# A change to a kernel

A Trainium2 kernel in raw Bass. Each change is traced through the code before it is run; then its result is given, and at the end why.

## The inputs

From the reference program:

~~~python
D_MODEL = 2048
BATCH = 1
SEQ = 256
DEPTH = 2
MIX_WIDTH = 2048
CONV_WIDTH = 1024
CONV_KERNEL = 31
MOBA_HEADS = 8
MOBA_HEAD_DIM = 128
MOBA_WIDTH = MOBA_HEADS * MOBA_HEAD_DIM
MOBA_BLOCK = 256
MOBA_TOPK = 3
MOBA_QCHUNK = 32
EVEN_IN = 3 * CONV_WIDTH + 4 * MOBA_WIDTH
DSA_HEADS = 16
DSA_HEAD_DIM = 128
DSA_WIDTH = DSA_HEADS * DSA_HEAD_DIM
Q_LORA = 512
KV_LORA = 256
IDX_HEADS = 16
IDX_DIM = 64
DSA_TOPK_MAX = 256
DSA_QCHUNK = 128
ODD_IN = Q_LORA + KV_LORA + IDX_DIM + IDX_HEADS + DSA_WIDTH
N_EVEN = (DEPTH + 1) // 2
N_ODD = DEPTH // 2
EPS = 1e-6
DEPTH_2 = 1
CHUNK = 64
GDN_HEAD_DIM = 128
GDN_WIDTH = D_MODEL // 2
GDN_HEADS = GDN_WIDTH // GDN_HEAD_DIM
SC_WIDTH = D_MODEL - GDN_WIDTH
GDN_CONV = 4
SC_CONV = 3
FFN_CONV = 3
N_MEM = 256
XATTN_HEADS = 4
XATTN_HEAD_DIM = D_MODEL // XATTN_HEADS
D_FF = ((8 * D_MODEL // 3 + 255) // 256) * 256
N_MIX_IN = 4 * GDN_WIDTH + 2 * GDN_HEADS + 3 * SC_WIDTH
_drawn_inputs = setup_inputs
def setup_inputs(seed=0):
    out = dict(first_inputs(seed))
    for name, value in second_inputs(seed + 1).items():
        if name != "x":
            out[name + "_2"] = value
    return out
def setup_inputs(seed=0):
    import zlib
    import numpy as np
    out = dict(_drawn_inputs(seed))
    spreads = {}
    factors = {'even_norm': 7.387,
     'even_b_glu': 8.0,
     'even_b_dw': 5.939,
     'even_conv_ln_g': 8.0,
     'even_conv_ln_b': 8.0,
     'even_b_pw': 6.928,
     'odd_norm': 4.069,
     'odd_q_norm': 5.566,
     'odd_kv_norm': 8.0,
     'odd_ik_ln_g': 5.506,
     'odd_ik_ln_b': 6.53,
     'mix_norm_2': 3.703,
     'gdn_out_norm_2': 34.821,
     'xattn_norm_2': 8.0,
     'mem_norm_2': 8.0,
     'ffn_norm_2': 21.149,
     'final_norm_2': 7.853}
    for name, (base, spread) in spreads.items():
        noise = np.random.default_rng([zlib.crc32(name.encode()), seed]).standard_normal(out[name].shape)
        drawn = base * np.exp(spread * noise) if base else spread * noise
        out[name] = jnp.asarray(drawn.astype(out[name].dtype))
    for name, factor in factors.items():
        out[name] = (out[name] * factor).astype(out[name].dtype)
    return out
~~~

## The kernel

This version passes the check below. Parts that the changes do not touch are left out, as marked.

~~~python
from contextlib import ExitStack, contextmanager
import numpy as np
import concourse.bass as bass
from concourse import mybir
F32 = mybir.dt.float32
F32R = mybir.dt.float32r
ACT = mybir.ActivationFunctionType
ALU = mybir.AluOpType
AX_X = mybir.AxisListType.X
P = 128
T = 256
TT = T // P
D = 2048
# ... lines 14 to 19 left out
HEADS = 8
MOBA_SCALE = DSA_SCALE = 128 ** -0.5
TAKEN = -3.0e38
DSA_HEADS = 16
# ... lines 24 to 28 left out
CHUNK = 64
# ... lines 30 to 32 left out
XT = D // XH // P
D_FF = 5632
FT = D_FF // P
A_ODD, A_X = HEADS, HEADS + DSA_HEADS
FFN_PARTS = [(0, 16), (16, 16), (32, 12)]
WIDE = 4 * P
V_AHEAD = 7
NORMS = ("even_norm", "odd_norm", "mix_norm", "x_norm", "mem_norm", "ffn_norm")
# ... lines 41 to 47 left out
    def __init__(self, name, units, kt, staged=False, wide=False):
        self.name, self.units, self.kt, self.staged, self.wide = name, units, kt, staged, wide
# ... lines 50 to 69 left out
        g.n0, g.s0, g.c0, g.d0, g.f0, g.w0 = n, st, c, paired, f, w
# ... lines 71 to 82 left out
        self.eng, self.sem, self.n, self.reg = eng, sem, 0, None
# ... lines 84 to 91 left out
        n0 = self.n
# ... lines 93 to 116 left out
        for name, src in table:
# ... lines 118 to 123 left out
class Steps:
    def __init__(self):
        self.count, self.place, self.order = {}, {}, []
# ... lines 127 to 138 left out
        both, first, second = (0, 1), (0,), (1,)
# ... lines 140 to 176 left out
        self.place[name, key] = (eng, self.count[eng])
        self.order.append((eng, name, key))
    def of(self, eng, first=0):
        return [(name, key) for e, name, key in self.order if e == eng][first:]
def build(nc, a, out):
    S = segments()
# ... lines 183 to 186 left out
    def place(name, shape, dt=F32, off=None):
        size = int(np.prod(shape[1:])) * (2 if dt == mybir.dt.bfloat16 else 4)
        if off is None:
            off, at[0] = at[0], (at[0] + size + 31) // 32 * 32
        assert base + off + size <= nc.sbuf_usable_end, (name, base + off + size - nc.sbuf_usable_end)
        return nc.alloc_sbuf_tensor_at(name, shape, dt, offset=base + off)
    KB = 1024
# ... lines 194 to 205 left out
    H_OFF = at[0]
    h_cat = place("h_cat", [P, KT, 2, T], F32R)
    h_hi, h_lo = h_cat[:, :, 0, :], h_cat[:, :, 1, :]
    stage = place("stage", [P, STG, PAD + T])
    prm = place("prm", [P, TABLES * P])
    ident = place("ident", [P, P])
# ... lines 212 to 217 left out
    tok_rstd = place("tok_rstd", [P, TT])
# ... lines 219 to 223 left out
    SCR = at[0]
    at[0] += 8 * KB + 256
    AR = at[0]
    xs = place("xs", [P, 2, TT, WIDE], off=SCR)
# ... lines 228 to 231 left out
    qe = place("qe", [P, HEADS, T], off=AR + 8 * KB)
# ... lines 233 to 236 left out
    bg = place("bg", [P, HEADS, T], off=AR + 32 * KB)
# ... lines 238 to 242 left out
    gate = place("gate", [P, DSA_HEADS, T], off=AR)
    qo = place("qo", [P, DSA_HEADS, T], off=AR + 16 * KB)
    ckv = place("ckv", [P, CKT, T], off=AR + 32 * KB)
    cq = place("cq", [P, QT, T], off=AR + 36 * KB)
    dbias = place("dbias", [P, TT, T], off=AR + 36 * KB)
    ik = place("ik", [P, T], off=AR + 40 * KB)
    iw = psq
# ... lines 250 to 256 stand in the diff
    cq_cat = place("cq_cat", [P, QT, 2, T], F32R, off=AR + 16 * KB)
    cq_hi, cq_lo = cq_cat[:, :, 0, :], cq_cat[:, :, 1, :]
    iq = place("iq", [P, 8, T], off=AR + 24 * KB)
    relu = place("relu", [P, 2, TT, T], off=SCR)
    isum = place("isum", [P, TT, T], off=SCR + 4 * KB)
    iwork = place("iwork", [P, TT, T], off=SCR + 6 * KB)
# ... lines 263 to 313 left out
    def p_slot(a_):
        return (a_ - A_ODD) % 3 if A_ODD <= a_ < A_X else a_ % 2
    def p_tile(a_):
        return p_third[:] if p_slot(a_) == 2 else pe_p[:, p_slot(a_)]
    ps = [nc.alloc_psum_tensor(f"ps{i}", [P, 512], F32) for i in range(8)]
    acc = ps[0:ACC]
# ... lines 320 to 327 stand in the diff
             "idx_ready", "relu_ready", "idx_added", "top_ready", "ql_ready", "ql_drained", "vd_ready", "vd_drained",
             "qkv_silu", "masks_ready", "state_zero", "gdn_pe", "gdn_act", "gdn_dve", "gdn_loaded",
             "mem_loaded", "mem_scaled", "ffn_silu", "ffn_prod", "act_ready",
             "act_chain", "dve_chain", "pool_chain"]
    sem = {n: nc.alloc_semaphore(n) for n in names}
# ... lines 333 to 345 left out
    H_GROUPS = {"conv": 0, "qe": 2, "ya": 4, "cq": 6, "cq_again": 7, "gate": 8, "gdn": 12, "xattn": 16}
# ... lines 347 to 349 left out
    def gate_tile(k):
        cat, first = gate_group(k // 4)
# ... lines 352 to 359 left out
    def emptied(g, units, add=0):
# ... lines 361 to 363 left out
    def gated_tile(g, jj):
        to, first = {"e_gt": (sig, 0), "e_gt1": (sig, 4), "e_bgate": (bg, 0), "e_agate": (ag, 0), "o_gate0": (gate, 0), "o_gate1": (gate, 8),
# ... lines 366 to 369 left out
    def chunk_src(g, c, k):
# ... lines 371 to 384 left out
        if g.name in start:
            w, col = start[g.name]
# ... lines 387 to 397 left out
    def wide_src(g, i, b):
# ... lines 399 to 401 left out
        w, col, t0 = where[g.name]
# ... lines 403 to 416 left out
    def load_rows(eng, row, loaded_):
        t, r, name, src = row
# ... lines 419 to 470 left out
    def _(pool):
# ... lines 472 to 483 left out
        for half in range(2):
# ... lines 485 to 500 left out
            load_uv(h)
        for s in range(DSA_HEADS - UKS):
# ... lines 503 to 509 stand in the diff
            v = mat[m][:, cols]
            if len(pattern) == 2:
# ... lines 512 to 514 left out
        first, second, both = slice(0, CHUNK), slice(CHUNK, P), slice(0, P)
# ... lines 516 to 535 left out
        pool.wait_ge(sem["h_ready"], H_GROUPS["gdn"] + 4)
# ... lines 537 to 554 left out
        pool.dma_start(gain_out[:], a["final_norm_2"].unsqueeze(0).to_broadcast([P, D])).then_inc(sem["gain_out_loaded"], 16)
# ... lines 556 to 563 left out
    assert S["x_out"].w0 % 2 == 0
    K_FIRST = S["g_out"].k0
    TURNS = {k: ((ps[6], ps[7], ps[2], ps[3]), 0, False) for k in (0, 1, 2, 5)}
    TURNS[4] = ((ps[0], ps[1], ps[6], ps[7]), K_FIRST, True)
# ... lines 568 to 573 stand in the diff
    def turned_tiles(norm, p):
        return (p + TURNS[norm][1] // 2) % 8
    PRM_BANK = 4
# ... lines 577 to 583 left out
    def _(pe):
        mm = nc.tensor.matmul
        def unit(g, j, n, i=None, rhs=None, tiles_ready=None, norm=None, read=None):
            slot, m = n % WHL, width(g, j)
            k0 = n if i is None else n + WHL * i
            pe.wait_ge(*((sem["first_lo"], 1) if i is None and n == 0 else (sem["lo_ready"], k0 + 1)))
            if i is not None:
                pe.wait_ge(*emptied(g, n - g.n0 - ACC + 1, WHL * i))
            elif g.f0 + j >= ACC:
                before, at = seg_of_narrow[g.f0 + j - ACC]
                pe.wait_ge(*emptied(before, at + 1))
            cat = h_cat if rhs is None else rhs
            o = bank(g, n)
            for step in range(g.kt):
                k = step
# ... lines 599 to 605 stand in the diff
                        pe.wait_ge(sem["lo_ready"], 1)
                first, end = step == 0, step == g.kt - 1
                if g.paired:
                    mm(o[:, 0:2 * T], whi[slot][:, k, :], flat(cat[:, k]), start=first, stop=False)
                    ins = mm(o[:, T:2 * T], wlo[slot][:, k, :], cat[:, k, 0, :], start=False, stop=end)
                else:
# ... lines 612 to 618 stand in the diff
            ins.then_inc(sem["acc_ready"], 1)
        def seg(name, tiles_ready=None, rhs=None, also=None, norm=None, read=None):
            g = S[name]
            straight = g.units % 4 != 0 or g.name == "o_small" or also
            for j in range(g.units if straight else 4):
                unit(g, j, g.n0 + j, None, rhs, tiles_ready if j == 0 else None, norm if j == 0 else None,
# ... lines 625 to 631 left out
        def wide_unit(g, j, cat, tiles_ready, act0, parts=range(TT), tile=None):
# ... lines 633 to 635 left out
            for t in parts:
# ... lines 637 to 639 left out
                for kk in range(g.kq):
                    step = q * g.kq + kk
                    k = (step + g.k0) % g.kt
                    if c == 0 and t == 0:
                        if tiles_ready is not None and step % 4 == 0:
                            pe.wait_ge(sem["h_ready"], tiles_ready + step // 4 + 1)
                        if act0 is not None and k % 2 == 0:
                            pe.wait_ge(sem["act_ready"], act0 + k // 2 + 1)
                    first, end = step == 0, step == g.kt - 1
                    hi, lo = quarter(whi[slot], g, kk), quarter(wlo[slot], g, kk)
# ... lines 650 to 653 left out
                if q == 3 and t == 0:
                    ins.then_inc(sem["row_ready"], 1)
            if t == TT - 1:
                ins.then_inc(sem["acc_ready"], 1)
        def wide_seg(name, cat=None, tiles_ready=None, act0=None, first=0, norm=None, rows_apart=False, tile=None):
            g = S[name]
            if rows_apart:
                for j in range(first, g.units - 4):
# ... lines 662 to 667 stand in the diff
                wide_unit(g, j, h_cat if cat is None else cat, tiles_ready, act0, tile=tile)
                if norm is not None and j >= 12:
                    turn(norm, 2 * (j - 12))
                    turn(norm, 2 * (j - 12) + 1)
        def turn(norm, p):
            n = 8 * norm_at[norm] + p
            b, o = turned_tiles(norm, p), turn_bank(norm, p)
            c, half = b // 2, b % 2
            if norm == 4:
                pe.wait_ge(sem["mem_scaled"], 2)
            else:
                pe.wait_ge(sem["scaled_dve"], 4 * scaled_at[norm] + c + 1)
                pe.wait_ge(sem["scaled_act"], 4 * scaled_at[norm] + c + 1)
            if p >= 4:
                pe.wait_ge(sem["ht_ready"], n - 3)
            for kk in range(2):
                k = 2 * b + kk
                for t in range(TT):
# ... lines 686 to 712 stand in the diff
        def turn_rows(t, o):
            r = COL["rows", t]
            return nc.tensor.transpose(o[:, 0:r], rows[0:r, t, :], ident[0:r, 0:r])
# ... lines 716 to 723 left out
        nc.tensor.transpose(ps[1][:, 0:GAIN], rows[0:GAIN, 0, :], ident[0:GAIN, 0:GAIN]).then_inc(sem["rows_turned"], 1)
# ... lines 725 to 749 left out
        def e_heads_beside(u0):
            def also(j):
                u_ = u0 + j
                if u_ == 1:
                    pe.wait_ge(sem["quarter_clear"], 1)
# ... lines 755 to 761 left out
                if 4 <= u_ < 4 + HEADS:
                    h = u_ - 4
                    pe.wait_ge(sem["pt_ready"], h + 1)
                    if h >= 2:
                        pe.wait_ge(sem["o_drained"], h - 1)
                    e_values(h, h).then_inc(sem["o_ready"], 1)
                if u_ == 10:
                    pe.wait_ge(sem["conv_total"], 1)
                    pe.wait_ge(sem["masked"], HEADS - 1)
                    mm(ps[2][:, 0:T], ones[:], xsq[:], start=True, stop=True).then_inc(sem["conv_mean"], 1)
                if u_ == 12:
                    pe.wait_ge(sem["conv_total"], 2)
                    pe.wait_ge(sem["masked"], HEADS)
                    mm(ps[3][:, 0:T], ones[:], xsq[:], start=True, stop=True).then_inc(sem["conv_var"], 1)
            return also
# ... lines 777 to 783 stand in the diff
            if j == 0:
                pe.wait_ge(sem["cq_sq"], 1)
# ... lines 786 to 831 left out
        for s in range(DSA_HEADS + 4):
# ... lines 833 to 865 left out
            if 4 <= s:
# ... lines 867 to 869 left out
                pe.wait_ge(sem["o_drained"], a_ - 1)
# ... lines 871 to 874 left out
            if s + V_AHEAD < DSA_HEADS:
                values(s + V_AHEAD)
            if s == DSA_HEADS:
# ... lines 878 to 884 stand in the diff
        A, B, C = (lambda hh: ps[2 + hh]), (lambda hh: ps[4 + hh]), (lambda hh: ps[6 + hh])
        def four(o, lhs, rhs, hh=None):
# ... lines 887 to 889 left out
        def turn4(o, src):
# ... lines 891 to 1039 left out
        pe.wait_ge(sem["ht_ready"], 8 * norm_at[4] + 6)
        seg("x_k", norm=4)
        wide_seg("x_v", norm=3)
        pe.wait_ge(sem["ht_ready"], 8 * norm_at[3] + 6)
# ... lines 1044 to 1074 left out
        def head_values(h):
            a_ = A_X + h
            pe.wait_ge(sem["pt_ready"], a_ + 1)
            pe.wait_ge(sem["o_drained"], a_)
            x_values(h, a_).then_inc(sem["o_ready"], 1)
        def heads_beside(j):
            for h in range(XH - 1):
                if j == XT * h + 4:
                    if h == 0:
                        pe.wait_ge(sem["emptied"], 2 * (S["x_v"].w0 + 4))
# ... lines 1085 to 1089 left out
        seg("x_q", norm=3, also=heads_beside, read="tiles_read")
        x_out = S["x_out"]
        pe.wait_ge(sem["masked"], A_X + 3)
        wide_unit(x_out, 0, h_cat, H_GROUPS["xattn"], None)
        head_scores(3)
# ... lines 1095 to 1101 stand in the diff
            wide_seg(f"f_down{p}", cat=act_cat, act0=BODY0[p], rows_apart=p == 2)
    @block.scalar
    def _(act):
        af = nc.scalar.activation
# ... lines 1106 to 1109 left out
        st = {"split": 1, "drained": 0, "squared": 0}
        def split(g, j, n, i=None):
            slot, m, kn = n % WHL, width(g, j), (n if i is None else n + 4 * i)
            c = g.c0 + (n - g.n0) // g.per_chunk
            act.wait_ge(loaded[c % RING], 16 * loads_to[c] + (0 if i is None else 16 * i))
            if i is not None or n >= WHL:
                act.wait_ge(sem["acc_ready"], kn - WHL + 1)
            if g.wide:
                size = g.kq * WIDE
                u0 = ((n - g.n0) % 2) * size
                af(flat(whi[slot])[:, 0:size], flat(ring[c % RING])[:, u0:u0 + size], ACT.Copy).then_inc(sem["hi_ready"], 1)
                return
            u0 = ((n - g.n0) % g.per_chunk) * P
            af(whi[slot][:, 0:g.kt, 0:m], chunk(c % RING, g)[:, :, u0:u0 + m], ACT.Copy).then_inc(sem["hi_ready"], 1)
        def drain(g, n, i=None):
# ... lines 1125 to 1129 left out
            src = bank(g, n)[:, T:2 * T] if g.paired else bank(g, n)[:, 0:T]
            at_j = bass.ds(jj, 1)
            if g.gated:
                if g.name == "e_bgate":
                    act.wait_ge(sem["conv_tap"], 2 * TAPS * (j // 2 + 1))
                ins = af(gated_tile(g, jj), src, ACT.Copy)
            elif g.staged:
                s, ks = g.s0 + j, g.s0 + j + (0 if i is None else 4 * i)
                act.wait_ge(sem["posted"], ks - STG + 1)
                ins = af(stage[:, s % STG, PAD:PAD + T], src, ACT.Copy)
            elif g.name in ("e_k", "e_q"):
# ... lines 1141 to 1147 stand in the diff
                elif j < QT + CKT:
                    ins = af(ckv[:, j - QT, :], src, ACT.Copy)
                elif j == 6:
                    ins = af(ik[:], src, ACT.Copy)
# ... lines 1152 to 1167 left out
            ins.then_inc(sem["drained"], 1)
# ... lines 1169 to 1182 left out
        def col(name, j=0):
            return prm[:, bass.ds(j + COL[name], 1)]
        def split_to(n1):
            for n in range(st["split"], n1):
                g, j = seg_of_unit[n]
                split(g, j, n)
            st["split"] = max(st["split"], n1)
# ... lines 1190 to 1222 left out
                act.wait_ge(sem["row_ready"], g.w0 + c + 1)
# ... lines 1224 to 1243 left out
        def wide_seg(name, beside):
            g = S[name]
            for j in range(g.units):
                split_to(g.n0 + j + 1)
                drain_to(g.n0 + j + 1 - LAG)
                if j >= 7 and j % 4 == 3:
                    beside(j // 4 - 1)
        def table_for_roots():
            af(root[:, 0, :], root[:, 0, :], ACT.Sqrt)
        def deviation(count, which=0):
            act.wait_ge(sem["totalled"], count)
            af(root[:, which, :], root[:, which, :], ACT.Sqrt, bias=eps[:], scale=1.0 / D).then_inc(sem["std_ready"], 1)
        def scaled(k, source, c, count=1):
            if c >= 2:
                act.wait_ge(sem["turned"], 8 * norm_at[k] + 2 * c - 2)
            af(xs[:, c % 2, 1, :], source, ACT.Copy, scale=tok_rstd[:, 1:2]).then_inc(sem["scaled_act"], count)
        def row_of(source, c):
            return source[:, 1, c * WIDE:(c + 1) * WIDE]
        def square_row(g, t):
            act.wait_ge(sem["emptied"], 2 * (g.w0 + 3) + t + 1)
            square(x[:, t, 3 * WIDE:], 0, t, 3)
# ... lines 1265 to 1285 stand in the diff
        def hi(k, p):
            act.wait_ge(sem["turned"], 8 * norm_at[k] + p + 1)
            b = turned_tiles(k, p)
            for kk in range(2):
                ins = af(h_hi[:, 2 * b + kk, :], turn_bank(k, p)[:, kk * T:(kk + 1) * T], ACT.Copy,
                         scale=col(NORMS[k], 2 * b + kk))
            ins.then_inc(sem["ht_hi"], 1)
# ... lines 1293 to 1307 left out
        def h_round(group0, groups, source, ready, tile0=0):
            for q in range(groups):
                ready(q)
                af(h_hi[:, tile0 + 4 * q:tile0 + 4 * q + 4], source(q), ACT.Copy).then_inc(sem["hhi_ready"], 1)
# ... lines 1312 to 1329 left out
        wide_seg("e_v", v_drain)
        section("e_bgate", 3)
        v_drain(1)
        def exp_step(a_):
            act.wait_ge(sem["max_ready"], a_ + 1)
            for qt in range(TT):
                v, k = p_tile(a_)[:, qt, :], p_slot(a_)
                ins = af(v, v, ACT.Exp, bias=small[:, k, qt:qt + 1], accum_out=small[:, k, 2 + qt:3 + qt])
            ins.then_inc(sem["exp_done"], 1)
        def pt_step(a_, pt, src, used, h):
            act.wait_ge(sem["pt_turned"], a_ + 1)
            if h >= 2:
                act.wait_ge(used, h - 1)
            af(pt[:, a_ % 2].rearrange("p a t -> p (a t)"), src[:], ACT.Copy).then_inc(sem["pt_ready"], 1)
# ... lines 1344 to 1354 stand in the diff
                    af(csq[:], conv[:], ACT.Square).then_inc(sem["conv_sq"], 1)
                if u_ == 15:
                    act.wait_ge(sem["conv_var"], 1)
                    af(rstd[:], ps[3][:, 0:T], ACT.Sqrt, bias=eps[:], scale=1.0 / CW).then_inc(sem["conv_std"], 1)
# ... lines 1359 to 1361 left out
        agate, pw, e_out = S["e_agate"], S["e_pw"], S["e_out"]
        split_to(pw.n0 + 1)
        drain_to(agate.n0 + 6)
        act.wait_ge(sem["conv_normed"], 1)
        for c in range(CT):
            af(conv[:, c, :], conv[:, c, :], ACT.Silu, bias=col("cln_b", c), scale=col("cln_g", c)).then_inc(sem["conv_silu"], 1)
        drain_to(agate.n0 + 7)
        functions_to("e_agate", 6)
        def conv_round(q):
            act.wait_ge(sem["agate_read"], q + 1)
            h_round(H_GROUPS["conv"] + q, 1, lambda _: conv[:, 4 * q:4 * q + 4],
                    lambda _: act.wait_ge(sem["conv_silu"], 4 * q + 4), 4 * q)
        def qe_round(q):
            if q == 0:
                act.wait_ge(sem["acc_ready"], agate.n0 + 8)
                act.wait_ge(sem["o_drained"], HEADS)
# ... lines 1378 to 1413 left out
                af(cq_hi[:], cq[:], ACT.Copy).then_inc(sem["hhi_ready"], 1)
# ... lines 1415 to 1429 left out
        act.wait_ge(sem["tiles_read"], 1)
# ... lines 1431 to 1444 left out
        def gate_round(q):
            act.wait_ge(sem["o_drained"], A_ODD + 4 * q + 4)
# ... lines 1447 to 1450 left out
            cat, first = gate_group(q)
            af(cat[:, first:first + 4, 0], gate[:, 4 * q:4 * q + 4], ACT.Copy).then_inc(sem["hhi_ready"], 1)
        for s in range(DSA_HEADS + 3):
            if s < DSA_HEADS:
                act.wait_ge(sem["ql_ready"], s + 1)
                if s >= 2:
                    act.wait_ge(sem["scores_ready"], A_ODD + s - 1)
                af(qlat[:, s % 2].rearrange("p a t -> p (a t)"), ql_bank(s)[:], ACT.Copy).then_inc(sem["ql_drained"], 1)
            if 1 <= s <= DSA_HEADS:
                exp_step(A_ODD + s - 1)
            if 3 <= s:
                pt_step(A_ODD + s - 3, pe_pt, ps[4], sem["o_ready"], A_ODD + s - 3)
# ... lines 1463 to 1472 left out
        wide_seg("o_out", mix_squares)
        drain_to(S["g_qkv"].n0)
        table_for_roots()
        square_row(S["o_out"], 0)
        act.wait_ge(sem["gained"], 7)
# ... lines 1478 to 1484 stand in the diff
        root_of(1, "totalled", 3, "std_ready")
        root_of(1, "totalled", 4, "std_ready", 1)
        halved_rows(2, 4, S["o_out"], [row_of(x, c) for c in range(3)] + [last_row])
# ... lines 1488 to 1579 left out
            af(h_hi[:, CT + 4 * q:CT + 4 * q + 4], ysc[:, 4 * q:4 * q + 4], ACT.Copy).then_inc(sem["hhi_ready"], 1)
# ... lines 1581 to 1593 left out
            af(h_hi[:, 4 * q:4 * q + 4], qkv[:, 4 * q:4 * q + 4], ACT.Copy).then_inc(sem["hhi_ready"], 1)
# ... lines 1595 to 1643 left out
                act.wait_ge(sem["tiles_read"], 3 + q + 1)
            else:
                act.wait_ge(sem["acc_ready"], S["x_q"].n0 + 16)
            act.wait_ge(sem["o_drained"], A_X + q + 1)
            af(h_hi[:, 4 * q:4 * q + 4], xk[:, 4 * q:4 * q + 4], ACT.Copy).then_inc(sem["hhi_ready"], 1)
# ... lines 1649 to 1697 left out
    def _(dve):
        ch = Chain(dve, sem["dve_chain"])
        tt, stt = nc.vector.tensor_tensor, nc.vector.scalar_tensor_tensor
        st = {"split": 1, "posted": 0}
        def col(name, j=0):
            return prm[:, bass.ds(j + COL[name], 1)]
# ... lines 1704 to 1731 left out
        def post(g, n, i=None):
# ... lines 1733 to 1736 left out
            at_j = bass.ds(jj % (2 * XT) if g.name == "x_q" else jj, 1)
            dve.wait_ge(sem["drained"], g.f0 + jj + 1)
# ... lines 1739 to 1772 left out
        def split_to(n1):
            for n in range(st["split"], n1):
                g, j = seg_of_unit[n]
                split(g, j, n)
            st["split"] = max(st["split"], n1)
# ... lines 1778 to 1805 left out
                    dve.wait_ge(sem["row_ready"], g.w0 + c + 1)
# ... lines 1807 to 1815 left out
        def wide_seg(name, beside, rows_apart=False):
            g = S[name]
            for j in range(g.units):
                if rows_apart and j == g.units - 1:
                    split_to(g.n0 + g.units)
                if j >= 7 and j % 4 == 3:
                    beside(j // 4 - 1)
                split_to(g.n0 + j + 1)
                post_to(g.n0 + j + 1 - LAG)
# ... lines 1825 to 1830 left out
        def lo(k, p):
            dve.wait_ge(sem["ht_hi"], 8 * norm_at[k] + p + 1)
# ... lines 1833 to 1836 left out
            ins.then_inc(sem["ht_ready"], 1)
        def scaled(k, source, c):
            if c >= 2:
                dve.wait_ge(sem["turned"], 8 * norm_at[k] + 2 * c - 2)
            nc.vector.tensor_scalar(xs[:, c % 2, 0, :], source[:, 0, c * WIDE:(c + 1) * WIDE], tok_rstd[:, 0:1], None,
                                    ALU.mult).then_inc(sem["scaled_dve"], 1)
        def first_rest(half):
            k = slice(8 * half, 8 * half + 8)
            dve.wait_ge(sem["first_hi"], half + 1)
            tt(wlo[0][:, k, :], chunk(0, order[0])[:, k, 0:P], whi[0][:, k, :].bitcast(F32), ALU.subtract)\
                .then_inc(sem["lo_ready" if half else "first_lo"], 1)
        def add_row(g, t):
            if t == 0:
                dve.wait_ge(sem["row_ready"], g.w0 + 4)
            else:
                dve.wait_ge(sem["acc_ready"], g.n0 + 16)
            v = x[:, t, 3 * WIDE:]
            tt(v, v, pair(g, 3)[t][:], ALU.add).then_inc(sem["emptied"], 1)
        def total_of(t, squared, which=0):
            dve.wait_ge(sem["squared"], squared)
            return nc.vector.tensor_reduce(root[:, which, t:t + 1], part[:, which, t], AX_X, ALU.add)
# ... lines 1858 to 1885 stand in the diff
                lo(k, 2 * c - 4), lo(k, 2 * c - 3)
                scaled(k, source, c)
            if k == 0:
                dve.wait_ge(sem["rows_turned"], 2)
                copy_params(range(1))
                split_to(2)
            for b in range(4, 8):
                lo(k, b)
        def norm(k, source, roots):
            total(SQUARES[k]).then_inc(sem["totalled"], 1)
            inverse(roots, tok_rstd).then_inc(sem["rstd_ready"], 1)
            dve.wait_ge(sem["rstd_ready"], roots)
            turned_rows(k, source)
        def h_rest(group0, q, source, tile0=0):
            dve.wait_ge(sem["hhi_ready"], group0 + q + 1)
            t = slice(tile0 + 4 * q, tile0 + 4 * q + 4)
            tt(h_lo[:, t], source, h_hi[:, t].bitcast(F32),
               ALU.subtract).then_inc(sem["h_ready"], 1)
# ... lines 1904 to 1927 left out
        def conv_taps(first, per_unit, from_unit=0):
# ... lines 1929 to 1939 left out
                        dve.wait_ge(sem["conv_tap"], n - 1)
                        ins = stt(o, win, w, o, ALU.mult, ALU.add)
                    ins.then_inc(sem["conv_tap"], 1)
# ... lines 1943 to 1954 left out
        def mask_step(a_, bias, scale, bank_=None):
# ... lines 1956 to 1958 left out
            src = (ps[2 + a_ % 2] if bank_ is None else bank_)[:]
# ... lines 1960 to 1967 left out
        def scale_step(a_):
            dve.wait_ge(sem["exp_done"], a_ + 1)
            k = p_slot(a_)
            ch.link(nc.vector.reciprocal(small[:, k, 4:6], small[:, k, 2:4]))
            tt(p_tile(a_), p_tile(a_), small[:, k, 4:6].unsqueeze(2).to_broadcast([P, TT, T]),
               ALU.mult).then_inc(sem["p_ready"], 1)
        def channel_sum(tiles):
            nc.vector.tensor_reduce(xsq[:], tiles[:].rearrange("p c t -> p t c"), AX_X, ALU.add).then_inc(sem["conv_total"], 1)
        def e_heads_beside(u0):
            taps = conv_taps(220, 7)
            def also(i, b):
                u_ = u0 + 4 * i + b
                if u_ == 0:
# ... lines 1981 to 1983 left out
                    ins.then_inc(sem["quarter_clear"], 1)
                if u_ < 4:
                    taps(0, b)
                if u_ == 9:
                    dve.wait_ge(sem["conv_tap"], TAPS * CT)
# ... lines 1989 to 2000 stand in the diff
                    channel_sum(csq)
                if u_ == 13:
                    dve.wait_ge(sem["conv_mean"], 1)
                    ch.link(nc.vector.tensor_scalar(psq[:], ps[2][:, 0:T], 1.0 / CW, None, ALU.mult))
                    mean = psq[:].unsqueeze(1).to_broadcast([P, CT, T])
                    tt(conv[:], conv[:], mean, ALU.subtract).then_inc(sem["conv_centred"], 1)
                if u_ == 15:
                    dve.wait_ge(sem["conv_std"], 1)
                    ch.link(nc.vector.reciprocal(rstd[:], rstd[:]))
                    dve.wait_ge(sem["conv_centred"], 1)
                    tt(conv[:], conv[:], rstd[:].unsqueeze(1).to_broadcast([P, CT, T]), ALU.mult)\
                        .then_inc(sem["conv_normed"], 1)
# ... lines 2013 to 2015 left out
        pw, e_out = S["e_pw"], S["e_out"]
# ... lines 2017 to 2057 left out
                dve.wait_ge(sem["hhi_ready"], H_GROUPS["cq"] + 1)
                tt(cq_lo[:], cq[:], cq_hi[:].bitcast(F32), ALU.subtract).then_inc(sem["h_ready"], 1)
# ... lines 2060 to 2098 left out
        dve.wait_ge(sem["hhi_ready"], H_GROUPS["cq_again"] + 1)
        tt(h_lo[:, 0:QT], cq[:], h_hi[:, 0:QT].bitcast(F32), ALU.subtract).then_inc(sem["h_ready"], 1)
# ... lines 2101 to 2104 left out
        def gate_rest(q):
            dve.wait_ge(sem["hhi_ready"], H_GROUPS["gate"] + q + 1)
            cat, first = gate_group(q)
            hi_, lo_ = cat[:, first:first + 4, 0], cat[:, first:first + 4, 1]
            tt(lo_, gate[:, 4 * q:4 * q + 4], hi_.bitcast(F32), ALU.subtract).then_inc(sem["h_ready"], 1)
# ... lines 2110 to 2113 left out
        for s in range(DSA_HEADS + 4):
# ... lines 2115 to 2118 left out
            if 4 <= s:
                h = s - 4
                dve.wait_ge(sem["o_ready"], A_ODD + h + 1)
                tt(gate[:, h, :], gate[:, h, :], O_BANKS[h % 2][:, 0:T], ALU.mult).then_inc(sem["o_drained"], 1)
            if s >= 10 and s % 2 == 0 and s < 18:
                split_to(S["o_out"].n0 + (s - 8) // 2)
# ... lines 2125 to 2133 stand in the diff
        def two_norms(t, squared, totalled, std, rstd, count):
            one, root1 = tok_rstd1[:, t:t + 1], root[:, 1, t:t + 1]
            total_of(t, squared).then_inc(sem[totalled], 1)
# ... lines 2137 to 2141 left out
            ch.link(inverse_of(t, std, count + 1, tok_rstd, 1))
            tt(tok_rstd[:, t:t + 1], tok_rstd[:, t:t + 1], one, ALU.mult).then_inc(sem[rstd], 1)
            dve.wait_ge(sem[rstd], count + 1)
        last = x[:, 1, 3 * WIDE:]
        add_row(S["o_out"], 0)
# ... lines 2147 to 2163 stand in the diff
        all4 = lambda m: m[:].unsqueeze(1).to_broadcast([P, 4, P])
        b4 = lambda bank_: bank_[:].rearrange("p (h c) -> p h c", h=4)
# ... lines 2166 to 2297 left out
        dve.wait_ge(sem["scaled_act"], 4 * 3)
# ... lines 2299 to 2304 left out
        dve.wait_ge(sem["ht_ready"], 8 * 3)
# ... lines 2306 to 2316 left out
            dve.wait_ge(sem["hhi_ready"], H_GROUPS["gdn"] + q + 1)
            k = slice(CT + 4 * q, CT + 4 * q + 4)
            tt(h_lo[:, k], ysc[:, 4 * q:4 * q + 4], h_hi[:, k].bitcast(F32), ALU.subtract).then_inc(sem["h_ready"], 1)
# ... lines 2320 to 2334 left out
            dve.wait_ge(sem["hhi_ready"], H_GROUPS["gdn"] + q + 3)
            k = slice(4 * q, 4 * q + 4)
            tt(h_lo[:, k], qkv[:, k], h_hi[:, k].bitcast(F32), ALU.subtract).then_inc(sem["h_ready"], 1)
# ... lines 2338 to 2374 left out
            ins.then_inc(sem["o_drained"], 1)
# ... lines 2376 to 2412 left out
                        dve.wait_ge(sem["gain_out_loaded"], 16)
# ... lines 2414 to 2426 left out
        total_of(0, SQUARES[6] - 1).then_inc(sem["half_totalled"], 1)
        inverse_of(0, "half_std", 5, tok_rstd).then_inc(sem["half_rstd"], 1)
        dve.wait_ge(sem["half_rstd"], 5)
# ... lines 2430 to 2459 left out
~~~

## The check

Each version is built for the chip and then run in the instruction-level simulator with its race detector on. The run must end, and the outputs must be finite and agree with the reference within bounds. A version can fail by a data race, a semaphore race, a deadlock, NaN or inf, wrong values, a read of memory that it has not written, or a refusal by the build. The simulator fills memory that was never written with NaN and refuses most reads of bytes that still belong to an earlier tile. The race detector takes semaphore waits and drains, with what follows from them, as order. Queue order serves between TensorE's matmuls and transposes, except in the row-tile case below; on another engine it does not order a compute instruction's write after an earlier compute instruction's read, whatever the distance. It also counts as data races, when nothing orders them, two engines on one PSUM bank and 32-partition quadrant, reads included; two matmuls from different row tiles of one tiling mode into one bank and quadrant; and two Pool instructions in which different Q7 cores both read or both write the same 16 partitions, the cores being counted from each operand's start partition. A wait on an engine's compute instruction covers its earlier compute instructions. Most reads of SBUF or PSUM bytes last written under another tensor's name are refused, padding included.

## Change 1, to the kernel above

~~~diff
--- before.py
+++ after.py
@@ -250,7 +250,7 @@
     ikt = xsq
     osq = place("osq", [P, 6, T], off=SCR)
     orq = place("orq", [P, 2, T], off=SCR + 6 * KB)
-    gain1 = place("gain1", [P, D], off=H_OFF + 20 * KB)
+    gain1 = place("gain1", [P, D], off=AR)
     gate_cat = place("gate_cat", [P, 8, 2, T], F32R, off=AR + 16 * KB)
     last_row = stage[:, 0:2, PAD:]
     iwt = place("iwt", [P, TT, IDX_HEADS], off=SCR + 8 * KB + 64)
@@ -320,8 +320,8 @@
     names = ["params_loaded", "tables_loaded", "tables_turned", "x_loaded00", "x_loaded01", "x_loaded10", "x_loaded11", "gain_loaded", "first_loaded", "first_hi", "first_lo", "consts_ready", "rows_turned", "params_ready",
              "hi_ready", "lo_ready", "acc_ready", "drained", "summed", "gated", "posted",
              "row_ready", "emptied", "squared", "gained", "totalled", "std_ready", "rstd_ready", "scaled_dve", "scaled_act", "turned",
-             "scaled_one", "half_totalled", "half_std", "half_rstd", "ht_hi", "ht_ready", "tiles_read", "agate_read", "hhi_ready", "h_ready", "x_normed", "gain1_loaded", "gain_out_loaded",
-             "conv_tap", "quarter_clear", "conv_total", "conv_mean", "conv_centred", "conv_sq", "conv_var", "conv_std", "conv_normed", "conv_silu",
+             "scaled_one", "turned_half", "half_hi", "half_ready", "half_totalled", "half_std", "half_rstd", "ht_hi", "ht_ready", "tiles_read", "agate_read", "hhi_ready", "h_ready", "x_normed", "gain1_loaded", "gain_out_loaded",
+             "conv_tap", "quarter_clear", "bg_ready", "conv_total", "conv_mean", "conv_centred", "conv_sq", "conv_var", "conv_std", "conv_normed", "conv_silu",
              "scores_ready", "masked", "max_ready", "exp_done", "p_ready", "pt_turned", "pt_ready",
              "o_ready", "o_drained", "out_scaled_dve", "out_scaled_act", "stored",
              "cq_sq", "cq_stat", "cq_std", "cq_normed", "ik_sq", "ik_var", "ik_std", "ckv_normed", "iw_turned", "iw_ready",
@@ -503,7 +503,7 @@
             load_uk(s + UKS)
             if s + UVS + V_AHEAD < DSA_HEADS:
                 load_uv(s + UVS + V_AHEAD)
-        pool.wait_ge(sem["o_drained"], A_ODD + DSA_HEADS)
+        pool.wait_ge(sem["h_ready"], H_GROUPS["gate"] + 4)
         pool.dma_start(gain1[:], a["final_norm"].unsqueeze(0).to_broadcast([P, D])).then_inc(sem["gain1_loaded"], 16)
         pool.wait_ge(sem["ht_ready"], 8 * 3)
         def select(m, cols, pattern, base_, mult, fill=0.0, op=ALU.is_ge):
@@ -568,6 +568,7 @@
     TURNS[3] = ((ps[0], ps[1], ps[6], ps[7]), 0, True)
     norm_at = {0: 0, 1: 1, 2: 2, 4: 3, 3: 4, 5: 5}
     scaled_at = {0: 0, 1: 1, 2: 2, 3: 3, 5: 4}
+    HALF_ORDER = (0, 2, 4, 6, 1, 3, 5, 7)
     HALVED = {1: 0, 2: 1, 5: 2}
     def turn_bank(norm, p):
         return TURNS[norm][0][p % 4]
@@ -599,7 +600,7 @@
                 if tiles_ready is not None and k % 4 == 0:
                     pe.wait_ge(sem["h_ready"], tiles_ready + k // 4 + 1)
                 if norm is not None:
-                    k = (step + TURNS[norm][1]) % g.kt
+                    k = 2 * HALF_ORDER[step // 2] + step % 2 if norm in HALVED else (step + TURNS[norm][1]) % g.kt
                     if step % 2 == 0:
                         pe.wait_ge(sem["ht_ready"], 8 * norm_at[norm] + step // 2 + 1)
                     if norm == 0 and step == 8:
@@ -612,7 +613,7 @@
                     mm(o[:m, 0:T], whi[slot][:, k, 0:m], cat[:, k, 0, :], start=first, stop=False)
                     mm(o[:m, 0:T], whi[slot][:, k, 0:m], cat[:, k, 1, :], start=False, stop=False)
                     ins = mm(o[:m, 0:T], wlo[slot][:, k, 0:m], cat[:, k, 0, :], start=False, stop=end)
-                if norm is not None and step % 2 == 1 and step // 2 + 4 < 8 and not TURNS[norm][2]:
+                if norm is not None and step % 2 == 1 and step // 2 + 4 < 8 and not TURNS[norm][2] and norm not in HALVED:
                     turn(norm, step // 2 + 4)
                 if read is not None and k % 4 == 3 and not end:
                     ins.then_inc(sem[read], 1)
@@ -662,6 +663,8 @@
                     wide_unit(g, j, h_cat if cat is None else cat, tiles_ready, act0, tile=tile)
                 for t in range(TT):
                     for j in range(g.units - 4, g.units):
+                        if norm is not None and t and j == g.units - 2:
+                            turn_ahead(norm)
                         wide_unit(g, j, h_cat if cat is None else cat, tiles_ready, act0, (t,), tile=tile)
                 return
             for j in range(first, g.units):
@@ -686,27 +689,26 @@
                     rows_ = memin[:, t, k * P:(k + 1) * P] if norm == 4 else xs[:, c % 2, t, (2 * half + kk) * P:(2 * half + kk + 1) * P]
                     ins = nc.tensor.transpose(o[:, kk * T + t * P:kk * T + (t + 1) * P], rows_, ident[:])
             ins.then_inc(sem["turned"], 1)
-        def turn_half(norm, p, t):
-            b, o = turned_tiles(norm, p), turn_bank(norm, p)
-            c, half = b // 2, b % 2
-            if t == 0:
+        def turn_quarter(norm, c):
+            o = TURNS[norm][0][c]
+            for i in range(4):
+                ins = nc.tensor.transpose(o[:, i * P:(i + 1) * P], xs[:, c % 2, c // 2, i * P:(i + 1) * P], ident[:])
+            return ins
+        def turn_ahead(norm):
+            for c in range(4):
                 pe.wait_ge(sem["scaled_dve"], 4 * scaled_at[norm] + c + 1)
-            elif c == 0:
-                pe.wait_ge(sem["scaled_one"], HALVED[norm] + 1)
-            else:
-                pe.wait_ge(sem["scaled_act"], 4 * scaled_at[norm] + c + 1)
-            for kk in range(2):
-                ins = nc.tensor.transpose(o[:, kk * T + t * P:kk * T + (t + 1) * P],
-                                          xs[:, c % 2, t, (2 * half + kk) * P:(2 * half + kk + 1) * P], ident[:])
-            return ins
+                turn_quarter(norm, c).then_inc(sem["turned_half"], 1)
         def turn_first(norm):
             if norm in HALVED:
-                for p in range(4):
-                    turn_half(norm, p, 0)
-                for n in range({1: 4, 2: 8, 5: 4}[norm]):
+                for n in range({1: 6, 2: 10, 5: 6}[norm]):
                     mm(ps[n % 2][:, 0:T], ident[:], causal[:, 0, :], start=True, stop=True)
-                for p in range(4):
-                    turn_half(norm, p, 1).then_inc(sem["turned"], 1)
+                for c in range(4):
+                    if c % 2:
+                        pe.wait_ge(sem["scaled_act"], 4 * scaled_at[norm] + c + 1)
+                    else:
+                        pe.wait_ge(sem["scaled_one"], 2 * HALVED[norm] + c // 2 + 1)
+                    pe.wait_ge(sem["half_ready"], 4 * HALVED[norm] + c + 1)
+                    turn_quarter(norm, c).then_inc(sem["turned"], 2)
                 return
             for b in range(4):
                 turn(norm, b)
@@ -777,7 +779,7 @@
         seg("e_bgate", also=e_heads_beside(0))
         seg("e_agate", also=e_heads_beside(8), read="agate_read")
         seg("e_pw", tiles_ready=H_GROUPS["conv"])
-        wide_seg("e_out", tiles_ready=H_GROUPS["qe"], rows_apart=True)
+        wide_seg("e_out", tiles_ready=H_GROUPS["qe"], rows_apart=True, norm=1)
         turn_first(1)
         seg("o_small", norm=1)
         def key_beside(j):
@@ -878,7 +880,7 @@
                 pe.wait_ge(sem["masked"], A_ODD + DSA_HEADS)
             if s in (DSA_HEADS, DSA_HEADS + 2, DSA_HEADS + 3):
                 wide_unit(S["o_out"], max(s - DSA_HEADS - 1, 0), None, H_GROUPS["gate"], None, tile=gate_tile)
-        wide_seg("o_out", tiles_ready=H_GROUPS["gate"], first=3, tile=gate_tile, rows_apart=True)
+        wide_seg("o_out", tiles_ready=H_GROUPS["gate"], first=3, tile=gate_tile, rows_apart=True, norm=2)
         turn_first(2)
         seg("g_qkv", norm=2)
         tr = nc.tensor.transpose
@@ -1095,7 +1097,7 @@
         wide_unit(x_out, 1, h_cat, H_GROUPS["xattn"], None)
         head_turn(3)
         head_values(3)
-        wide_seg("x_out", tiles_ready=H_GROUPS["xattn"], first=2, rows_apart=True)
+        wide_seg("x_out", tiles_ready=H_GROUPS["xattn"], first=2, rows_apart=True, norm=5)
         turn_first(5)
         for p in range(3):
             seg(f"f_up{p}", norm=5 if p == 0 else None)
@@ -1141,7 +1143,7 @@
                 ins = af({"e_k": ke, "e_q": qe}[g.name][:, at_j, :].rearrange("p a t -> p (a t)"), src, ACT.Copy)
             elif g.name == "e_bgate":
                 act.wait_ge(sem["conv_tap"], 2 * TAPS * (j // 2 + 1))
-                ins = af(bg[:, at_j, :].rearrange("p a t -> p (a t)"), src, ACT.Silu)
+                ins = af(bg[:, at_j, :].rearrange("p a t -> p (a t)"), src, ACT.Copy)
             elif g.name == "o_small":
                 if j < QT:
                     ins = af(cq[:, j, :], src, ACT.Copy)
@@ -1265,21 +1267,41 @@
         def root_of(t, totalled, count, std, which=0):
             act.wait_ge(sem[totalled], count)
             af(root[:, which, t:t + 1], root[:, which, t:t + 1], ACT.Sqrt, bias=eps[:], scale=1.0 / D).then_inc(sem[std], 1)
+        def hi_ahead(k, g):
+            act.wait_ge(sem["row_ready"], g.w0 + 4)
+            for c in range(4):
+                act.wait_ge(sem["turned_half"], 4 * HALVED[k] + c + 1)
+                for i in range(4):
+                    ins = af(h_hi[:, 4 * c + i, 0:P], TURNS[k][0][c][:, i * P:(i + 1) * P], ACT.Copy,
+                             scale=col(NORMS[k], 4 * c + i))
+                ins.then_inc(sem["half_hi"], 1)
+        def hi_rest(k, n):
+            p = HALF_ORDER[n]
+            act.wait_ge(sem["turned"], 8 * norm_at[k] + 2 * (p // 2) + 2)
+            if n >= 4:
+                act.wait_ge(sem["ht_ready"], 8 * norm_at[k] + n - 3)
+            for kk in range(2):
+                i = 2 * (p % 2) + kk
+                ins = af(h_hi[:, 2 * p + kk, P:2 * P], TURNS[k][0][p // 2][:, i * P:(i + 1) * P], ACT.Copy,
+                         scale=col(NORMS[k], 2 * p + kk))
+            ins.then_inc(sem["ht_hi"], 1)
         def halved_rows(k, roots, free, sources):
             act.wait_ge(sem["rstd_ready"], roots)
-            for c in range(5):
-                if 1 <= c < 4:
-                    scaled(k, sources[c], c, 2 if c == 1 else 1)
+            for c in (1, 3):
+                act.wait_ge(sem["turned_half"], 4 * HALVED[k] + c + 1)
+                af(xs[:, 1, c // 2, :], sources[c], ACT.Copy, scale=tok_rstd[:, 1:2]).then_inc(sem["scaled_act"], 2)
                 if c == 1:
                     act.wait_ge(sem["acc_ready"], free.n0 + free.units)
-                if c >= 1:
-                    hi(k, 2 * c - 2), hi(k, 2 * c - 1)
+                for n in (0,) if c == 1 else range(1, 8):
+                    hi_rest(k, n)
         def halved_norm(k, roots, halves, g, then):
             drain_to(S[then].n0)
             table_for_roots()
             square_row(g, 0)
             root_of(0, "half_totalled", halves, "half_std")
-            split_to(S[then].n0 + 3)
+            split_to(S[then].n0 + 1)
+            hi_ahead(k, g)
+            split_to(S[then].n0 + 2)
             square_row(g, 1)
             root_of(1, "totalled", roots, "std_ready")
             halved_rows(k, roots, g, [row_of(x, c) for c in range(4)])
@@ -1344,11 +1366,15 @@
         def e_heads_beside(u0):
             def also(i, b):
                 u_ = u0 + 4 * i + b
-                if 4 <= u_ < 4 + HEADS:
-                    exp_step(u_ - 4)
                 if 6 <= u_ < 6 + HEADS:
                     h = u_ - 6
                     pt_step(h, pe_pt, ps[4 + h % 2], sem["o_ready"], h)
+                if 5 <= u_ < 5 + HEADS and u_ % 2:
+                    h = u_ - 5
+                    act.wait_ge(sem["drained"], S["e_bgate"].f0 + h + 2)
+                    af(bg[:, h:h + 2, :], bg[:, h:h + 2, :], ACT.Silu).then_inc(sem["bg_ready"], 1)
+                if 4 <= u_ < 4 + HEADS:
+                    exp_step(u_ - 4)
                 if u_ == 14:
                     act.wait_ge(sem["conv_centred"], 1)
                     act.wait_ge(sem["o_ready"], HEADS)
@@ -1478,7 +1504,9 @@
         square(x[:, 0, 3 * WIDE:], 1, 0, 3)
         root_of(0, "half_totalled", 2, "half_std")
         root_of(0, "half_totalled", 3, "half_std", 1)
-        split_to(S["g_qkv"].n0 + 3)
+        split_to(S["g_qkv"].n0 + 1)
+        hi_ahead(2, S["o_out"])
+        split_to(S["g_qkv"].n0 + 2)
         square_row(S["o_out"], 1)
         act.wait_ge(sem["gained"], 8)
         square(last_row, 1, 1, 3)
@@ -1858,28 +1886,46 @@
         def inverse_of(t, std, count, rstd, which=0):
             dve.wait_ge(sem[std], count)
             return nc.vector.reciprocal(rstd[:, t:t + 1], root[:, which, t:t + 1])
-        def one_scaled(k, source):
-            nc.vector.tensor_scalar(xs[:, 0, 1, :], source[:, 1, 0:WIDE], tok_rstd[:, 1:2], None, ALU.mult)\
-                .then_inc(sem["scaled_one"], 1)
+        def first_half(k, then):
+            for c in range(4):
+                nc.vector.tensor_scalar(xs[:, c % 2, c // 2, :], x[:, 0, c * WIDE:(c + 1) * WIDE], tok_rstd[:, 0:1], None,
+                                        ALU.mult).then_inc(sem["scaled_dve"], 1)
+            split_to(S[then].n0 + 1)
+            for c in range(4):
+                dve.wait_ge(sem["half_hi"], 4 * HALVED[k] + c + 1)
+                for i in range(4):
+                    ins = stt(h_lo[:, 4 * c + i, 0:P], TURNS[k][0][c][:, i * P:(i + 1) * P], col(NORMS[k], 4 * c + i),
+                              h_hi[:, 4 * c + i, 0:P].bitcast(F32), ALU.mult, ALU.subtract)
+                ins.then_inc(sem["half_ready"], 1)
+        def second_half(k):
+            for n, p in enumerate(HALF_ORDER):
+                dve.wait_ge(sem["ht_hi"], 8 * norm_at[k] + n + 1)
+                for kk in range(2):
+                    i = 2 * (p % 2) + kk
+                    ins = stt(h_lo[:, 2 * p + kk, P:2 * P], TURNS[k][0][p // 2][:, i * P:(i + 1) * P],
+                              col(NORMS[k], 2 * p + kk), h_hi[:, 2 * p + kk, P:2 * P].bitcast(F32), ALU.mult, ALU.subtract)
+                ins.then_inc(sem["ht_ready"], 1)
+        def two_scaled(k):
+            for c in (0, 2):
+                dve.wait_ge(sem["turned_half"], 4 * HALVED[k] + c + 1)
+                nc.vector.tensor_scalar(xs[:, 0, c // 2, :], x[:, 1, c * WIDE:(c + 1) * WIDE], tok_rstd[:, 1:2], None,
+                                        ALU.mult).then_inc(sem["scaled_one"], 1)
         def halved_norm(k, roots, halves, g, then):
             post_to(S[then].n0)
             add_row(g, 0)
             total_of(0, SQUARES[k] - 1).then_inc(sem["half_totalled"], 1)
             inverse_of(0, "half_std", halves, tok_rstd).then_inc(sem["half_rstd"], 1)
             dve.wait_ge(sem["half_rstd"], halves)
-            scaled(k, x, 0)
-            scaled(k, x, 1)
-            split_to(S[then].n0 + 2)
+            first_half(k, then)
             add_row(g, 1)
             total_of(1, SQUARES[k]).then_inc(sem["totalled"], 1)
             inverse_of(1, "std_ready", roots, tok_rstd).then_inc(sem["rstd_ready"], 1)
             dve.wait_ge(sem["rstd_ready"], roots)
-            one_scaled(k, x)
-            turned_rows(k, x)
+            two_scaled(k)
+            second_half(k)
         def turned_rows(k, source):
-            if k not in HALVED:
-                scaled(k, source, 0)
-                scaled(k, source, 1)
+            scaled(k, source, 0)
+            scaled(k, source, 1)
             for c in (2, 3):
                 if k == 0:
                     first_rest(c - 2)
@@ -1989,12 +2035,11 @@
                     channel_sum(conv)
                 if 4 <= u_ < 4 + HEADS:
                     mask_step(u_ - 4, causal, MOBA_SCALE)
-                if 5 <= u_ < 5 + HEADS:
-                    scale_step(u_ - 5)
+                    scale_step(u_ - 4)
                 if 7 <= u_ < 7 + HEADS:
                     h = u_ - 7
                     dve.wait_ge(sem["o_ready"], h + 1)
-                    dve.wait_ge(sem["drained"], S["e_bgate"].f0 + h + 1)
+                    dve.wait_ge(sem["bg_ready"], h // 2 + 1)
                     tt(qe[:, h, :], ps[6 + h % 2][:, 0:T], bg[:, h, :], ALU.mult).then_inc(sem["o_drained"], 1)
                 if u_ == 14:
                     dve.wait_ge(sem["conv_sq"], 1)
@@ -2125,9 +2170,10 @@
             if s in (11, 15, 18):
                 gate_rest((s - 11) // 3)
         gate_rest(3)
-        dve.wait_ge(sem["gain1_loaded"], 16)
         def o_step(c):
             add(S["o_out"], c)
+            if c == 0:
+                dve.wait_ge(sem["gain1_loaded"], 16)
             gain(gain1, c, SQUARES[1] + 4 * c, 0)
         wide_seg("o_out", o_step, rows_apart=True)
         post_to(S["g_qkv"].n0)
@@ -2147,17 +2193,15 @@
         dve.wait_ge(sem["squared"], SQUARES[2] - 3)
         tt(x[:, 0, 3 * WIDE:], x[:, 0, 3 * WIDE:], gain1[:, 3 * WIDE:], ALU.mult).then_inc(sem["gained"], 1)
         two_norms(0, SQUARES[2] - 2, "half_totalled", "half_std", "half_rstd", 2)
-        scaled(2, x, 0)
-        scaled(2, x, 1)
-        split_to(S["g_qkv"].n0 + 2)
+        first_half(2, "g_qkv")
         add_row(S["o_out"], 1)
         dve.wait_ge(sem["emptied"], 2 * S["o_out"].w0 + 8)
         two = lambda v: v.rearrange("p (a t) -> p a t", a=2)
         tt(last_row, two(last), two(gain1[:, 3 * WIDE:]), ALU.mult).then_inc(sem["gained"], 1)
         two_norms(1, SQUARES[2], "totalled", "std_ready", "rstd_ready", 3)
-        one_scaled(2, x)
+        two_scaled(2)
         ch.link(tt(last, last, gain1[:, 3 * WIDE:], ALU.mult))
-        turned_rows(2, x)
+        second_half(2)
         seg("g_qkv", links=12)
         A, B, C = (lambda hh: ps[2 + hh]), (lambda hh: ps[4 + hh]), (lambda hh: ps[6 + hh])
         t3 = lambda name, n=TT: sm[name][:].rearrange("p (t h) -> p t h", t=n)
~~~

### Trace

1. Hunks in order.
- `gain1` moves from `H_OFF + 20 KB` to `AR`, the 8 KB of `gate` heads 0-7. Its DMA now waits for `h_ready >= 12`.
- New semaphores: `turned_half`, `half_hi`, `half_ready`, `bg_ready`.
- `HALF_ORDER`: for norms 1, 2 and 5, `unit` permutes k and drops `turn`.
- PE: `turn_ahead(norm)` runs at t=1, j=units-2. `turn_quarter` fills bank `TURNS[norm][0][c]` (ps6, ps7, ps2, ps3) from `xs[:, c%2, c//2]`. `turn_first` issues 6/10/6 filler matmuls into ps0/ps1, then four quarters, each `turned` +2.
- ACT: the `e_bgate` drain becomes Copy and Silu moves into `also`. New `hi_ahead` and `hi_rest`, rewritten `halved_rows`, and `split_to` is reduced to n0+2.
- DVE: `first_half`, `second_half`, `two_scaled`. `scale_step` runs one unit earlier, the `qe` product waits for `bg_ready`, and the `gain1_loaded` wait moves into `o_step`.

2. `gain1` over `gate`. Are the last readers of heads 0-7 finished?
- `gate_rest(q)` reads the gate and increments `h_ready`; q=3 gives 8+3+1 = 12.
- It waits for `hhi_ready >= 12`, so ACT's gate reads are covered. DVE's earlier gate accesses are covered by the same instruction.
- PE reads `gate_tile`, which comes from `cat`.
- The first reader, `gain(...)` at c=0, follows the `gain1_loaded` wait. The pool wait closes this.

3. Counts for norm 1 (`scaled_at` 1, `norm_at` 1, `HALVED` 0).
- `scaled_dve` goes 5..8 and PE waits 4+c+1.
- `scaled_act` gets +2 twice, giving 6 and 8; PE waits 6 (c=1) and 8 (c=3).
- `scaled_one` gives 1 and 2; PE waits 1 and 2.
- `turned` gives 10, 12, 14, 16; `hi_rest` waits 8+2(p//2)+2, which is 10, 12, 14, 16 for p = 0, 2, 4, 6.
- `ht_hi` and `ht_ready` get eight increments each. Their totals per norm equal the old ones, so later constants such as `ht_ready >= 8*3` hold.

4. Values. Do the second-row slots match what `turn_quarter` reads?
- DVE writes `xs[:,0,0]` (c=0) and `xs[:,0,1]` (c=2). ACT writes `xs[:,1,0]` (c=1) and `xs[:,1,1]` (c=3). These equal `xs[c%2, c//2]`.
- Each overwrite waits `turned_half >= c+1`, the read of that slot.
- Tile 2p+kk = 4(p//2) + 2(p%2) + kk matches bank p//2, column block i.
- PE step pair n consumes tiles 2·`HALF_ORDER[n]` after `ht_ready >= 8+n+1`. The mapping is consistent.

5. ACT against DVE on one bank.
- First half: DVE waits `half_hi >= c+1` before reading bank c, and the PE rewrite waits `half_ready`.
- Second half: n=4 (p=1, ps6) waits `ht_ready >= 8+1`, DVE's n=0 on ps6. n=7 (ps3) waits 8+4, DVE's n=3. DVE's step n waits `ht_hi >= n+1`.
- The alternation per bank is ordered.

6. `h_cat` columns 0:P are overwritten while row 1 of `e_out` is still running.
- `hi_ahead` waits `row_ready >= w0+4`, the end of the t=0 matmuls.
- The operand lines 650-653 are left out, so it is not shown that t=1 reads only columns P:2P.
- Columns P:2P are written after `acc_ready >= n0+units`. DVE follows through `ht_hi`.

7. Does `turn_ahead` hit a bank of `pair(g, 3)`?
- With rows apart, units 12-15 accumulate t=1 of chunk 3, and the transposes land after unit 13.
- The definition of `pair` is left out. The passing fillers wrote ps0/ps1 with `start=True` while ps[6,7,2,3] were being turned, before `add_row(g,1)` had necessarily read `pair(g,3)[1]`.
- That leaves ps4/ps5 for pair 3, and either ps2/ps3 or ps0/ps1 for chunk 2.
- Chunk 2's `add` precedes `first_half` on DVE, and `scaled_dve` covers it.
- Readers of ps6/ps7 from the attention phase precede the `h_ready` waits of the segment.

8. Deadlock around `turn_ahead`?
- PE stops before unit 14 (t=1) for `scaled_dve`. That needs `add_row(g,0)` (`row_ready` w0+4, already given), ACT's `square_row(g,0)` and `root_of(0)`.
- `drain_to` and `post_to(then.n0)` precede these; their bodies for wide units are left out.
- ACT then runs `split_to(n0+1)`, which waits `acc_ready >= kn-WHL+1`. With four slots, as `n + 4*i` suggests, this is g.n0+13, given by unit 12 at t=1, before the stop.
- Would `hi_ahead` block? It needs only `turned_half`.
- `split_to(n0+2)` needs unit 13, also done.
- DVE's `split_to(n0+1)` sits after its four scalings. No cycle is found.

9. Later splits.
- ACT has split units n0 and n0+1; DVE has split only n0 before `second_half`.
- PE's first unit needs `lo_ready >= n0+1` and then `ht_ready`. Both come before DVE's `seg`, which resumes from `st["split"]`.
- For `g_qkv` and `f_up0` the narrow section code is left out, so whether it assumes a particular count of pre-split units is not shown.

10. The last chunk for norm 2.
- `first_half` reads `x[:,0,3*WIDE:]`, written by the `gained` product. ACT squared it after `gained >= 7`, and DVE waited `half_std`, so the read is ordered.
- `two_scaled` reads chunks 0 and 2 only. ACT's c=3 reads `last_row` into a 2-D `xs[:,1,1,:]`, the same operand pair as in `scaled`: 512 elements on each side.
- `tt(last, last, gain1)` overwrites x row 1 chunk 3. ACT's `square_row` read of it is covered by `two_norms`' `squared` wait.

11. First writes to `xs` in `first_half`, which has no wait.
- `xs[:,0,1]` and `xs[:,1,1]` are now written early, by DVE.
- Earlier readers are the previous norm's transposes, long covered through `ht_hi`, and SCR aliases (such as `relu` and `isum`, possibly `square` scratch).
- The destination of `square` is left out. The old early writes of `xs[:,c%2,0]` already interleave across the same 8 KB, so aliasing would have shown there.

12. `bg` Silu.
- At u_=5, h=0, ACT waits `drained >= f0+2` on its own engine.
- The passing DVE waited `f0+1` at u_=7, which bounds the drain only loosely. If `also(5)` precedes the drain of unit 1 in ACT's program, ACT waits on itself.
- `section("e_bgate", 3)` suggests a lag of 3, which puts units 0-2 drained by u_=5. At u_=11 the need is f0+8, with unit 7 drained at about 10.
- The section body is left out. Pairs h = 0, 2, 4, 6 give `bg_ready` 1..4 against h//2+1.
- `gated_tile` lists `e_bgate`. If `g.gated` holds for it, the edited `elif` is dead and a `functions_to` would apply a second Silu. The printed lines do not decide this, although the duplicate `conv_tap` wait in the gated branch points to leftover code in one of the two branches.

13. `scale_step(u_-4)` directly after `mask_step`.
- ACT order at u_ is `pt_step(u_-6)`, Silu, `exp_step(u_-4)`. DVE blocks on `exp_done`.
- ACT's `pt_step(h)` needs `pt_turned`, which comes from `p_ready` two units earlier, and `o_ready >= h-1`, which PE gives at u_-2.
- Both lie in the past. The slot a%2 reuse waits are in the unshown body of `mask_step`.

14. Forecast. No fault follows from the printed lines: counts, slots and bank alternation close. The riskiest new access is the early `turn_quarter` into ps2/ps3/ps6/ps7 in the middle of the accumulation, closed by `pe.wait_ge(sem["scaled_dve"], ...)`. The open points rest on unseen lines: a second Silu on `bg` (wrong values), the self-wait on `drained` (deadlock), and a race on `h_cat` or `xs`. A pass is expected, with moderate confidence.

Verdict before the run: it passes the check (chance of passing: 57 in 100).

### Result

The version passed the check. It also gave the right result on a Trainium2 chip.

## Why change 1 passed

A near version failed with a data race:

~~~text
PsumBankConflict: PSUM bank conflict (core 0): DVE READ(ps6) and the earlier Activation READ(ps6) both use PSUM bank 6, partitions 0-31, and nothing orders them: the earlier instruction is Activation instruction #263 and engine DVE is only synchronized with Activation instructions through #261.
Prior Instruction I-13134 : ACT Activation out=[dt.float32r@h_cat_54_set+1664:[[8192, 128], [1, 128]]] in=[dt.float32@ps6_set+384:[[512, 128], [1, 128]], 0, dt.float32@prm_56_set+67:[[1024, 128], [1, 1]], 0] func=ActivationFunctionType.Copy  update:S[ht_hi]++1
[cut]
~~~

From that version to this one:

~~~diff
--- before.py
+++ after.py
@@ -569,4 +569,5 @@
     norm_at = {0: 0, 1: 1, 2: 2, 4: 3, 3: 4, 5: 5}
     scaled_at = {0: 0, 1: 1, 2: 2, 3: 3, 5: 4}
+    HALF_ORDER = (0, 2, 4, 6, 1, 3, 5, 7)
     HALVED = {1: 0, 2: 1, 5: 2}
     def turn_bank(norm, p):
@@ -600,5 +601,5 @@
                     pe.wait_ge(sem["h_ready"], tiles_ready + k // 4 + 1)
                 if norm is not None:
-                    k = (step + TURNS[norm][1]) % g.kt
+                    k = 2 * HALF_ORDER[step // 2] + step % 2 if norm in HALVED else (step + TURNS[norm][1]) % g.kt
                     if step % 2 == 0:
                         pe.wait_ge(sem["ht_ready"], 8 * norm_at[norm] + step // 2 + 1)
@@ -1275,6 +1276,9 @@
                              scale=col(NORMS[k], 4 * c + i))
                 ins.then_inc(sem["half_hi"], 1)
-        def hi_rest(k, p):
+        def hi_rest(k, n):
+            p = HALF_ORDER[n]
             act.wait_ge(sem["turned"], 8 * norm_at[k] + 2 * (p // 2) + 2)
+            if n >= 4:
+                act.wait_ge(sem["ht_ready"], 8 * norm_at[k] + n - 3)
             for kk in range(2):
                 i = 2 * (p % 2) + kk
@@ -1289,6 +1293,6 @@
                 if c == 1:
                     act.wait_ge(sem["acc_ready"], free.n0 + free.units)
-                for p in (0, 1) if c == 1 else range(2, 8):
-                    hi_rest(k, p)
+                for n in (0,) if c == 1 else range(1, 8):
+                    hi_rest(k, n)
         def halved_norm(k, roots, halves, g, then):
             drain_to(S[then].n0)
@@ -1895,6 +1899,6 @@
                 ins.then_inc(sem["half_ready"], 1)
         def second_half(k):
-            for p in range(8):
-                dve.wait_ge(sem["ht_hi"], 8 * norm_at[k] + p + 1)
+            for n, p in enumerate(HALF_ORDER):
+                dve.wait_ge(sem["ht_hi"], 8 * norm_at[k] + n + 1)
                 for kk in range(2):
                     i = 2 * (p % 2) + kk
~~~

The tightest place is the second-half readout. `turn_quarter` puts four tiles in one bank, so p = 2c and p = 2c+1 both read `TURNS[k][0][p // 2]`, and both ScalarE (`hi_rest`) and VectorE (`second_half`) read it.

The deciding rule comes from the check and from the Trainium skill, "PSUM — Partial Sum Buffer": two engines on one bank and quadrant collide, reads included, even on disjoint columns.

In the near version ScalarE ran `for p in (0, 1)` with no wait on VectorE. VectorE's p=0 waited only `ht_hi >= 8*norm_at[k] + 1`. The message names a ScalarE copy from `ps6_set+384` into `h_cat_54_set+1664` (tile 3, since 3·512+128 = 1664) that updates `ht_hi`. That is p=1, kk=1, instruction #263. VectorE is synchronized only through #261, two copies earlier, the end of p=0. The racing read is then VectorE's p=0, because its p=1 waits for one more `ht_hi`, which covers #263.

In this version `HALF_ORDER` visits ps6, ps7, ps2, ps3 once each before any second visit. `act.wait_ge(sem["ht_ready"], 8 * norm_at[k] + n - 3)` holds ScalarE's return at step n until VectorE's step n-4 on that bank has finished, and `ht_hi >= n + 1` orders VectorE after ScalarE. The reordering without that wait was not run. The permuted `k` in `unit` makes TensorE consume tiles in the order `ht_ready` releases them.

The trace in hindsight. Step 5 decided it: its waits, `ht_ready >= 9` for n=4 on ps6 and `>= 12` for n=7 on ps3, recount correctly and close the conflict the near version hit. Step 8 is false where it says that `hi_ahead` needs only `turned_half`: it first waits `row_ready >= g.w0 + 4`, as step 6 says, although that count has been given by then. Step 13 is false where it has PE give `o_ready >= h-1` at u_-2: ACT's `pt_step(h)` runs at u_ = h+6 and PE's `e_values(h-2)` at its u_ = h+2, which is u_-4, so the conclusion that it lies in the past stands. Step 11's inference that aliasing would have shown does not follow, because the old early writes covered only `xs[:, 0, 0]` and `xs[:, 1, 0]`, and scratch confined to the other two slots would not have met them.

Steps 6, 7, 9, 11, 12 and 13 rested on left-out lines. Step 7 guessed the banks of `pair(g, 3)`, step 8 guessed four weight slots, and step 12 guessed a lag of 3. Step 14 ranked the early `turn_quarter` riskiest, while the only failing run points at the second-half reads of step 5.

The pass settles the doubts on a second Silu of `bg`, the self-wait on `drained`, and unordered accesses to `h_cat` or `xs` in the simulator.

To carry over. When a change packs several tiles into one PSUM bank that ScalarE and VectorE both read, list the bank of every read step and check that each return of one engine to a bank waits on the other engine's previous read of it; different columns do not separate them.
